# A change to a kernel

A Trainium2 kernel in raw Bass. Each change is traced through the code before it is run; then its result is given, and at the end why.

## The inputs

From the reference program:

~~~python
D_MODEL = 1024
BATCH = 1
SEQ = 256
DEPTH = 1
CONV_WIDTH = 512
CONV_KERNEL = 3
N_HEADS = 8
HEAD_DIM = 64
ATTN_WIDTH = N_HEADS * HEAD_DIM
MOBA_BLOCK = 256
MOBA_TOPK = 3
QUERY_CHUNK = 32
N_GROUPS = 4
EXPERTS_PER_GROUP = 8
N_EXPERTS = N_GROUPS * EXPERTS_PER_GROUP
EXPERT_TOPK = 2
D_EXPERT = 256
LN_EPS = 1e-5
IN_COLS = 3 * CONV_WIDTH + 3 * ATTN_WIDTH + 2 * D_MODEL
SPLITS = [CONV_WIDTH, 2 * CONV_WIDTH, 3 * CONV_WIDTH,
          3 * CONV_WIDTH + ATTN_WIDTH, 3 * CONV_WIDTH + 2 * ATTN_WIDTH,
          3 * CONV_WIDTH + 3 * ATTN_WIDTH, 3 * CONV_WIDTH + 3 * ATTN_WIDTH + D_MODEL]
kernel_name = 'hybrid_conv_moba_hmoe'
_drawn_inputs = setup_inputs
def setup_inputs(seed: int = 0) -> dict:
    key = jax.random.key(seed)
    ks = jax.random.split(key, 16)
    beta = (8.0 * DEPTH) ** -0.25
    nrm = lambda k, shape, sc: jax.random.normal(k, shape, jnp.float32) * sc
    ones = lambda n: jnp.ones((n,), jnp.float32)
    col_scale = jnp.concatenate([
        ones(CONV_WIDTH), ones(CONV_WIDTH), beta * ones(CONV_WIDTH),
        ones(ATTN_WIDTH), ones(ATTN_WIDTH), beta * ones(ATTN_WIDTH), ones(2 * D_MODEL)])
    return {
        'x': nrm(ks[0], (BATCH, SEQ, D_MODEL), 1.0),
        'w_in': nrm(ks[1], (DEPTH, D_MODEL, IN_COLS), D_MODEL ** -0.5) * col_scale,
        'conv_w': nrm(ks[2], (DEPTH, CONV_KERNEL, CONV_WIDTH), CONV_KERNEL ** -0.5),
        'w_out_conv': nrm(ks[3], (DEPTH, CONV_WIDTH, D_MODEL), beta * CONV_WIDTH ** -0.5),
        'w_out_attn': nrm(ks[4], (DEPTH, ATTN_WIDTH, D_MODEL), beta * ATTN_WIDTH ** -0.5),
        'w_o': nrm(ks[5], (DEPTH, D_MODEL, D_MODEL), beta * D_MODEL ** -0.5),
        'ln1_g': 1.0 + nrm(ks[6], (DEPTH, D_MODEL), 0.02),
        'ln1_b': nrm(ks[7], (DEPTH, D_MODEL), 0.02),
        'w_router_group': nrm(ks[8], (DEPTH, D_MODEL, N_GROUPS), D_MODEL ** -0.5),
        'w_router_expert': nrm(ks[9], (DEPTH, D_MODEL, N_EXPERTS), D_MODEL ** -0.5),
        'w_gate': nrm(ks[10], (DEPTH, N_EXPERTS, D_MODEL, D_EXPERT), beta * D_MODEL ** -0.5),
        'w_up': nrm(ks[11], (DEPTH, N_EXPERTS, D_MODEL, D_EXPERT), beta * D_MODEL ** -0.5),
        'w_down': nrm(ks[12], (DEPTH, N_EXPERTS, D_EXPERT, D_MODEL), beta * D_EXPERT ** -0.5),
        'ln2_g': 1.0 + nrm(ks[13], (DEPTH, D_MODEL), 0.02),
        'ln2_b': nrm(ks[14], (DEPTH, D_MODEL), 0.02),
    }
def setup_inputs(seed=0):
    import zlib
    import numpy as np
    out = dict(_drawn_inputs(seed))
    spreads = {}
    factors = {'ln1_b': 2.755, 'ln2_g': 7.51, 'ln2_b': 7.873, 'ln1_g': 2.675}
    for name, (base, spread) in spreads.items():
        noise = np.random.default_rng([zlib.crc32(name.encode()), seed]).standard_normal(out[name].shape)
        drawn = base * np.exp(spread * noise) if base else spread * noise
        out[name] = __import__('jax').numpy.asarray(drawn.astype(out[name].dtype))
    for name, factor in factors.items():
        out[name] = (out[name] * factor).astype(out[name].dtype)
    return out
~~~

## The kernel

This version passes the check below. Parts that the changes do not touch are left out, as marked.

~~~python
import numpy as np
import concourse.bass as bass
from concourse import mybir
from contextlib import ExitStack
F32 = mybir.dt.float32
F32R = mybir.dt.float32r
BF16 = mybir.dt.bfloat16
I32 = mybir.dt.int32
ALU = mybir.AluOpType
ACT = mybir.ActivationFunctionType
AX = mybir.AxisListType
P = 128
SEQ, DM = 256, 1024
TT = SEQ // P
KC = DM // P
CW, AW = 512, 512
CC = CW // P
NH, HD = 8, 64
NG, EPG, DE = 4, 8, 256
NE = NG * EPG
FC = DE // P
QE = 4
NQ = NE // QE
SLOTS = P // QE
NL = NG + NE
EPS = 1e-5
ALPHA = 2.0 ** 0.25
SCALE = HD ** -0.5
MASKED = -1e30
MAX_ROUNDS = NQ + TT * SEQ // SLOTS
N_CONSTS = 12
N_SMALL = 16 * 7
FAR = 1e6
COL_B, COL_C, COL_X, COL_Q, COL_K, COL_V = (CW * i for i in range(6))
COL_GA = 3 * CW + 3 * AW
COL_GB = COL_GA + DM
GRP = 2 * P
NRAW, NSPL = 2, 4
HALF = 512
X1_PARTS = TT
WARM_X, WARM_UNIT, WARM_NORM = 8, 8, 4
WARM_ROUND = 4, 3
def hybrid_block(nc, x, w_in, conv_w, w_out_conv, w_out_attn, w_o, ln1_g, ln1_b,
                 w_router_group, w_router_expert, w_gate, w_up, w_down, ln2_g, ln2_b, out):
    x_v = x[0, :, :].rearrange("(t p) d -> p t d", p=P)
    out_v = out[0, :, :].rearrange("(t p) d -> p t d", p=P)
    win_v = w_in[0, :, :].rearrange("(p k) c -> p k c", k=KC)
    wc_v = w_out_conv[0, :, :].rearrange("(j p) d -> p j d", p=P)
    wa_v = w_out_attn[0, :, :].rearrange("(j p) d -> p j d", p=P)
    wo_v = w_o[0, :, :].rearrange("(j p) d -> p j d", p=P)
    convw_v = conv_w[0, :, :].rearrange("i (j p) -> p j i", p=P)
    gcol_v = ln1_g[0, :].rearrange("(p k) -> p k", k=KC)
# ... lines 53 to 55 left out
    wg_v = w_gate[0, :, :, :].rearrange("e (p k) f -> p e k f", k=KC)
    wu_v = w_up[0, :, :, :].rearrange("e (p k) f -> p e k f", k=KC)
    wd_v = w_down[0, :, :, :].rearrange("e (p j) d -> p e j d", j=FC)
    ctx = ExitStack()
    with ctx:
        def sb(name, shape, dt=F32, where=ctx):
            return where.enter_context(nc.sbuf_tensor(name, shape, dt))
        def sem(name):
            return ctx.enter_context(nc.semaphore(name))
# ... lines 65 to 80 left out
        before = sb("before", [P, P], BF16)
# ... lines 82 to 95 left out
        moments = sb("moments", [P, TT, 2])
        rstd = sb("rstd", [P, TT])
        shift = sb("shift", [P, 1])
# ... lines 99 to 101 left out
        bounds = sb("bounds", [P, 16], I32)
# ... lines 103 to 123 left out
        dn = sb("dn", [P, QE, FC, DM])
# ... lines 125 to 157 left out
        xg = sb("xg", [P, KC, P], where=xg_scope)
        xg_scope.close()
        ys = sb("ys", [P, DM])
# ... lines 161 to 166 left out
        put = sb("put", [P, SEQ])
        sg = sb("sg", [P, DE])
        hs = sb("hs", [P, DE])
        hT = sb("hT", [P, FC, P])
# ... lines 171 to 174 left out
        bank = [ctx.enter_context(nc.psum_tensor(f"bank{i}", [P, HALF], F32)) for i in range(8)]
        gu = [gu0, gu1]
        dn_early = [dn_z, dn_o, dn_x]
        NE_EARLY = len(dn_early)
# ... lines 179 to 181 left out
        small_in = sem("small_in")
        raw_in = [sem(f"raw_in{i}") for i in range(NRAW)]
        ln_in = sem("ln_in")
        gu_in = [sem(f"gu_in{i}") for i in range(2)]
        dn_in = sem("dn_in")
        dn_early_in = sem("dn_early_in")
        ln_row_done = sem("ln_row_done")
        ln2_in = sem("ln2_in")
        ln2_done = sem("ln2_done")
        dn_cols_in = [sem(f"dn_cols_in{i}") for i in range(2)]
        out_done = sem("out_done")
        ident_done = sem("ident_done")
        consts = sem("consts")
        pool_link = sem("pool_link")
        xT_ps = sem("xT_ps")
        xh_done = sem("xh_done")
        xl_done = sem("xl_done")
        hi_done = sem("hi_done")
        lo_done = sem("lo_done")
# ... lines 201 to 223 left out
        shift_done = sem("shift_done")
# ... lines 225 to 236 left out
        routed = sem("routed")
        rank_ps = sem("rank_ps")
        rank_read = sem("rank_read")
        rounds_done = sem("rounds_done")
        y_link = sem("y_link")
        last_normed = sem("last_normed")
        last_done = sem("last_done")
        round_link = sem("round_link")
        bank_free = {b: sem(f"bank_free{b}") for b in (4, 5, 6, 7)}
        pick_done = sem("pick_done")
        xg_ps = sem("xg_ps")
        xg_a = sem("xg_a")
        xg_v = sem("xg_v")
        put_ps = sem("put_ps")
        put_done = sem("put_done")
        gate_ps = sem("gate_ps")
        gu_ps = sem("gu_ps")
        pickw_done = sem("pickw_done")
        sg_done = sem("sg_done")
        hT_ps = sem("hT_ps")
        y_ps = sem("y_ps")
        added = sem("added")
        phase_a = ([("q", 0), ("q", 1), ("k", 0), ("k", 1), ("v", 0), ("v", 1)]
                   + [(n, c) for c in range(CC // 2) for n in ("cc", "cx", "cb")])
        lead = [("ga", 0), ("gb", 0)]
        NA = len(phase_a)
        PB = NA + len(lead)
        JP = KC // 2
        START = {"q": COL_Q, "k": COL_K, "v": COL_V, "cc": COL_C, "cx": COL_X, "cb": COL_B,
# ... lines 266 to 269 left out
        UNITS = 2 * len(sequence)
        U0 = 2 * PB
        UPJ = 8
        UA = 12
        assert U0 % NSPL == 0 and PB % NRAW == 0 and UPJ % NSPL == 0
        def unit(n):
            return sequence[n // 2][0], 2 * sequence[n // 2][1] + n % 2
        def evacuated(n):
            mine = ("q", "k", "v", "cc")
            on_act = unit(n)[0] in mine
            return on_act, sum((unit(m)[0] in mine) == on_act for m in range(n + 1))
        block = ctx.enter_context(nc.Block())
        @block.sync
        def _(sp):
            def load_pair(slot, kind, idx):
# ... lines 285 to 294 left out
                else:
                    for i in range(2):
                        sp.dma_start(dst[:, :, i * P:(i + 1) * P],
                                     wo_v[:, bass.ds(idx * 2 + i, 1), :].rearrange(
                                         "p a (k c) -> p (a k) c", k=KC)).then_inc(s, 16)
            def load_gu(h, q, experts=range(QE), parts=range(2)):
                for c in parts:
                    for e in experts:
                        sp.dma_start(gu[h][:, e, c, :, :],
                                     (wg_v, wu_v)[c][:, bass.ds(q * QE + e, 1), :, :]).then_inc(gu_in[h], 16)
            def load_dn_one(q, e):
                sp.dma_start(dn[:, bass.ds(e, 1), :, :],
                             wd_v[:, bass.ds(q * QE + e, 1), :, :]).then_inc(dn_in, 16)
            def load_dn(q):
                for e in range(QE):
                    load_dn_one(q, e)
            def load_dn_cols(h, q):
                for e in range(QE):
                    sp.dma_start(dn[:, e, :, h * HALF:(h + 1) * HALF],
                                 wd_v[:, q * QE + e, :, h * HALF:(h + 1) * HALF]
                                 ).then_inc(dn_cols_in[h], 16)
            for t in range(TT):
                sp.dma_start(x1[:, t, :], x_v[:, t, :]).then_inc(x_in, 16)
            ahead = [(e, c) for e in range(QE) for c in range(2)]
            for n in range(PB):
                if n >= NRAW:
                    sp.wait_ge(lo_done, 2 * (n - NRAW + 1))
                load_pair(n % NRAW, *sequence[n])
                if n == 1:
                    for dst, src in ((wr[:, :, 0:NG], wrg_v), (wr[:, :, NG:NL], wre_v),
                                     (gcol[:, :], gcol_v), (bcol[:, :], bcol_v),
                                     (convw[:, :, 0], convw_v[:, :, 0]), (convw[:, :, 1], convw_v[:, :, 1]),
                                     (convw[:, :, 2], convw_v[:, :, 2])):
                        sp.dma_start(dst, src, allow_slow_non_contiguous=True).then_inc(small_in, 16)
                if n >= NRAW and n % 3 != 1 and ahead:
                    e, c = ahead.pop(0)
                    sp.dma_start(gu0[:, e, c, :, :], (wg_v, wu_v)[c][:, e, :, :]).then_inc(gu_in[0], 16)
            assert not ahead
            with sp.Fori(0, JP - 1) as j:
# ... lines 334 to 344 left out
            def load_dn_early(i):
                sp.dma_start(dn_early[i][:, :, :], wd_v[:, QE + i, :, :]).then_inc(dn_early_in, 16)
            sp.wait_ge(unit_done, UNITS - 6)
            load_gu(1, 1, [0])
# ... lines 349 to 353 left out
            sp.wait_ge(acc_done, 2 * TT)
            load_gu(1, 1, [2, 3], parts=[1])
            sp.wait_ge(logit_ps, 1)
            load_dn_early(1)
            sp.wait_ge(x1p_done, TT)
            load_dn_early(2)
            sp.wait_ge(rounds_done, 1)
            def through(q):
                return sp.value_load(bounds[0:1, bass.ds(q, 1)], min_val=1, max_val=MAX_ROUNDS)
            over = through(1)
            sp.wait_ge(gate_ps, over)
            load_gu(0, 2, parts=[0])
            sp.wait_ge(y_ps, 2 * over)
            for e in range(NE_EARLY, QE):
                load_dn_one(1, e)
            load_gu(0, 2, parts=[1])
            sp.wait_ge(y_ps, 2 * through(2))
            for i, v in enumerate((ln1_g, ln1_b)):
                sp.dma_start(ln_row[0:1, i, :], v[0:1, :]).then_inc(ln_in, 16)
            load_dn(2)
            def load_quad(h, q):
                sp.wait_ge(gu_ps, through(q - 1))
                load_gu(h, q)
                sp.wait_ge(y_ps, 2 * through(q))
                load_dn(q)
            for q in range(3, NQ - 1):
                load_quad(q % 2, q)
            sp.wait_ge(gu_ps, through(NQ - 2))
            load_gu((NQ - 1) % 2, NQ - 1)
            sp.wait_ge(y_ps, 2 * through(NQ - 1))
            for h in range(2):
                load_dn_cols(h, NQ - 1)
            for t in range(TT):
                for h in range(2):
                    cols = slice(h * HALF, (h + 1) * HALF)
                    if (t, h) == (TT - 1, 1):
                        sp.wait_ge(last_done, 1)
                    else:
                        sp.wait_ge(x1_done, X1_PARTS + 2 * t + h + 1)
                    sp.dma_start(out_v[:, t, cols], result[:, t, cols]).then_inc(out_done, 16)
            sp.wait_ge(out_done, 16 * 2 * TT)
        @block.gpsimd
        def _(pool):
            linked = [0]
            def link(ins):
                linked[0] += 1
                ins.then_inc(pool_link, 1)
                pool.wait_ge(pool_link, linked[0])
            def const(ins):
                ins.then_inc(consts, 1)
# ... lines 404 to 448 left out
            pool.wait_ge(ln2_in, 32)
            for i, v in enumerate((lng, lnb)):
                pool.partition_broadcast(v[:, :], ln_row[0:1, i, :]).then_inc(ln2_done, 1)
            for t in range(TT):
                pool.wait_ge(moment_done, TT + t + 1)
                pool.tensor_tensor(rstd[:, t:t + 1], moments[:, t, 1:2], half_neg[:, 0:1],
                                   ALU.pow).then_inc(rstd_done, 1)
            pool.wait_ge(rstd_done, 2 * TT)
            t = TT - 1
            link(pool.tensor_tensor(shift[:, 0:1], moments[:, t, 0:1], rstd[:, t:t + 1], ALU.mult))
            pool.tensor_scalar(shift[:, 0:1], shift[:, 0:1], -1.0, None,
                               ALU.mult).then_inc(shift_done, 1)
            cols = slice(HALF, DM)
            pool.wait_ge(ln2_done, 2)
            pool.wait_ge(last_normed, 1)
            link(pool.tensor_tensor(result[:, 1, cols], result[:, 1, cols], lng[:, cols], ALU.mult))
            pool.tensor_tensor(result[:, 1, cols], result[:, 1, cols], lnb[:, cols],
                               ALU.add).then_inc(last_done, 1)
        @block.scalar
        def _(act):
            def high(n, j=None):
                pair, s, more = n // 2, n % NSPL, 0 if j is None else j
                if n % 2 == 0:
                    act.wait_ge(raw_in[pair % NRAW], more * 16 * UPJ // NRAW + 32 * (pair // NRAW + 1))
                if n >= NSPL:
                    by_pair = n % 2 == 0 and unit(n - NSPL)[0] == "v"
                    act.wait_ge(unit_done, more * UPJ + n - NSPL + 1 + by_pair)
                act.activation(wh[:, s, :].rearrange("p (k c) -> p k c", k=KC),
                               raw[:, pair % NRAW, :].rearrange("p (k c) -> p k c", k=KC)
                               [:, :, n % 2 * P:(n % 2 + 1) * P], ACT.Copy).then_inc(hi_done, 1)
            def attention(i):
                c = i // 3
                if i % 3 == 0 and 1 <= c <= CC:
                    for j in range(2):
# ... lines 483 to 485 left out
                        act.activation(pT[:, j, :, :],
                                       bank[2 + j][:, 0:3 * P].rearrange("p (b q) -> p b q", b=3),
                                       ACT.Copy).then_inc(pT_done, 1)
                if i % 3 == 0 and c < CC:
                    for j in range(2):
# ... lines 491 to 496 left out
                if i % 3 == 2 and 1 <= c <= CC:
                    act.wait_ge(pv_ps, c)
                    act.activation(oh[:, c - 1, :], bank[6 + (c - 1) % 2][:, 0:SEQ],
                                   ACT.Copy).then_inc(oh_done, 1)
            for b in range(KC // 2):
                act.wait_ge(xT_ps, b + 1)
                act.activation(xh[:, 2 * b:2 * b + 2, :],
                               bank[b][:, :].rearrange("p (k s) -> p k s", k=2),
                               ACT.Copy).then_inc(xh_done, 1)
            for n in range(NSPL):
                high(n)
            for n in range(U0):
# ... lines 509 to 514 left out
                if kind == "q":
                    act.activation(qT[:, c, :], src, ACT.Copy, scale=SCALE).then_inc(evac_a, 1)
                elif kind == "k":
                    act.activation(kT[:, c, :], src, ACT.Copy).then_inc(evac_a, 1)
                elif kind == "v":
                    act.activation(vv[:, n % 2, c // 2 * GRP:(c // 2 + 1) * GRP], src,
                                   ACT.Copy).then_inc(evac_a, 1)
                elif kind == "cc":
                    if c >= 2:
                        act.wait_ge(evac_v, evacuated(n - 4)[1])
                    act.activation(cc_t[:, c % 2, :], src, ACT.Copy).then_inc(evac_a, 1)
                high(n + NSPL)
                if kind == "cb":
                    act.wait_ge(z_done, c + 1)
                    act.activation(zh[:, c, :], z_t[:, :], ACT.Copy).then_inc(zh_done, 1)
            def gates():
                for m in range(2):
                    act.activation(sig[:, m, :], bank[4 + m][:, :], ACT.Sigmoid).then_inc(sig_done, 1)
            def y_high(j, m):
                act.wait_ge(y_done, 2 * j + m + 1)
                act.activation(yh[:, m, :], yt[:, m, :], ACT.Copy).then_inc(yh_done, 1)
            act.wait_ge(unit_done, U0)
            gates()
# ... lines 538 to 547 left out
            for t in range(TT):
                for h in range(2):
                    act.wait_ge(acc_done, 2 * t + h + 1)
                    act.activation(x1[:, t, h * HALF:(h + 1) * HALF], bank[2 * t + h][:, :],
                                   ACT.Copy).then_inc(z_sb[t], 1)
            for b in (4, 5, 6):
                t, g = (b - 4) // 2, b % 2
                act.wait_ge(x1T_ps, b - 3)
                act.activation(x1T[:, g * KC // 2:(g + 1) * KC // 2, t * P:(t + 1) * P],
                               bank[b][:, :].rearrange("p (k s) -> p k s", s=P),
                               ACT.Copy).then_inc(bank_free[b], 1)
            act.wait_ge(neg_mean_done, 1)
            for t in range(TT):
                act.wait_ge(z_sb[t], 2)
                act.activation(x1p[:, t, :, :], x1[:, t, :].rearrange("q (p k) -> q k p", k=KC), ACT.Identity,
                               scale=rstd[:, t:t + 1], bias=neg_mean[:, t:t + 1]).then_inc(x1p_done, 1)
            def take_gathered(n):
                act.wait_ge(xg_ps, 2 * n - 1)
                for k in range(KC // 2):
                    ins = act.activation(xg[:, k, :], bank[4][:, k * P:(k + 1) * P], ACT.Identity,
                                         scale=gcol[:, k:k + 1], bias=bcol[:, k:k + 1])
                ins.then_inc(xg_a, 1)
            def compute(n):
                act.wait_ge(gu_ps, n)
                act.activation(sg[:, :], bank[6][:, 0:DE], ACT.Sigmoid).then_inc(sg_done, 1)
                act.wait_ge(put_ps, n)
                act.activation(put[:, :], bank[7][:, SEQ:2 * SEQ], ACT.Copy).then_inc(put_done, 1)
                act.wait_ge(hT_ps, n)
                act.activation(hT[:, :, :], bank[7][:, 0:SEQ].rearrange("p (j s) -> p j s", j=FC),
                               ACT.Copy).then_inc(bank_free[7], 1)
                act.wait_ge(y_ps, 2 * n - 1)
                act.activation(ys[:, 0:HALF], bank[4][:, :], ACT.Copy).then_inc(bank_free[4], 1)
            act.wait_ge(gexp_in, 1)
            act.activation(e_out, e_in, ACT.Exp).then_inc(gexp_done, 1)
            take_gathered(1)
            act.wait_ge(rounds_done, 1)
            last = act.value_load(bounds[0:1, NQ + 1:NQ + 2], min_val=NQ - 1, max_val=MAX_ROUNDS)
            act.wait_ge(pickw_done, TT)
            with act.Fori(0, last) as c:
                compute(c + 1)
                take_gathered(c + 2)
            compute(last + 1)
            act.wait_ge(shift_done, 1)
            act.activation(result[:, 1, HALF:DM], bank[3][:, :], ACT.Identity, scale=rstd[:, 1:2],
                           bias=shift[:, 0:1]).then_inc(last_normed, 1)
        @block.vector
        def _(dve):
            linked = [0]
            def link(ins):
                linked[0] += 1
                ins.then_inc(dve_link, 1)
                dve.wait_ge(dve_link, linked[0])
            def low(n, j=None):
                pair, s, more = n // 2, n % NSPL, 0 if j is None else j
                dve.wait_ge(hi_done, more * UPJ + n + 1)
                dve.tensor_tensor(wl[:, s, :].rearrange("p (k c) -> p k c", k=KC),
                                  raw[:, pair % NRAW, :].rearrange("p (k c) -> p k c", k=KC)
                                  [:, :, n % 2 * P:(n % 2 + 1) * P],
                                  wh[:, s, :].bitcast(F32).rearrange("p (k c) -> p k c", k=KC),
                                  ALU.subtract).then_inc(lo_done, 1)
            def attention(i):
                c = i // 3
                if i % 3 == 0 and c < CC:
# ... lines 611 to 618 left out
                    for j in range(2):
                        dve.wait_ge(score_sb, 2 * c + j + 1)
                        dve.tensor_reduce(nmax[:, j, 0:1], sc[:, j, 0, :], AX.X, ALU.max, negate=True)
                        dve.tensor_reduce(nmax[:, j, 1:2], sc[:, j, 1:3, :], AX.XY, ALU.max,
                                          negate=True).then_inc(nmax_done, 1)
                if i % 3 == 1 and c < CC:
                    dve.wait_ge(exp_done, 2 * c + 2)
# ... lines 626 to 677 left out
            def y_chunk(j, m):
                dve.wait_ge(unit_done, UPJ * j + U0 + m + 1)
                dve.wait_ge(sig_done, 2 * j + m + 1)
                dve.tensor_tensor(sig[:, m, :], sig[:, m, :], bank[6 + m][:, :],
                                  ALU.mult).then_inc(y_link, 1)
                dve.wait_ge(y_link, 2 * j + m + 1)
                dve.tensor_tensor(yt[:, m, :], sig[:, m, 0:SEQ], sig[:, m, SEQ:2 * SEQ],
                                  ALU.add).then_inc(y_done, 1)
            def y_low(j, m):
                dve.wait_ge(yh_done, 2 * j + m + 1)
                dve.tensor_tensor(yl[:, m, :], yt[:, m, :], yh[:, m, :].bitcast(F32),
                                  ALU.subtract).then_inc(yl_done, 1)
# ... lines 690 to 700 left out
            def variance(t):
                link(dve.bn_aggr(moments[:, t, :], stats[:, t, :, :]))
                dve.tensor_scalar(moments[:, t, 1:2], moments[:, t, 1:2], EPS, None,
                                  ALU.add).then_inc(moment_done, 1)
# ... lines 705 to 713 left out
            dve.tensor_copy(x1T[:, KC // 2:KC, P:2 * P],
                            bank[7][:, :].rearrange("p (k s) -> p k s", s=P)).then_inc(bank_free[7], 1)
            dve.wait_ge(rstd_done, 2)
            dve.scalar_tensor_tensor(neg_mean[:, :], moments[:, :, 0], -1.0, rstd[:, :],
# ... lines 718 to 723 left out
            link(ins)
            def over(v, n):
                return v.unsqueeze(2).to_broadcast([P, TT, n])
            def first_max(v, key, n, top, eq, hot, scratch, op=ALU.is_equal):
                link(dve.tensor_reduce(top, v, AX.X, ALU.max))
                for t in range(TT):
                    ins = dve.scalar_tensor_tensor(eq[:, t, :], v[:, t, :], top[:, t:t + 1], key,
                                                   ALU.is_ge, ALU.mult)
                link(ins)
                link(dve.tensor_reduce(scratch, eq, AX.X, ALU.max))
                link(dve.tensor_tensor(hot, eq, over(scratch, n), op))
# ... lines 735 to 761 left out
            rf, ri = rounds_f[0:1, :, :], rounds_i[0:1, 0, 0:NQ]
            dve.tensor_reduce(rf[:, 0, NQ:2 * NQ], counts, AX.X, ALU.max).then_inc(rank_read, 1)
            link(dve.tensor_scalar(rank[:, :, :], rank[:, :, :], -FAR, None, ALU.add))
            def pick_slots(quad):
                for t in range(TT):
                    dve.tensor_tensor(pick[:, t, :, :],
                                      slot_id[:, :].unsqueeze(1).to_broadcast([P, QE, SLOTS]),
                                      rank[:, t, bass.ds(quad * QE, QE)].unsqueeze(2).to_broadcast(
                                          [P, QE, SLOTS]), ALU.is_equal).then_inc(pick_done, 1)
            pick_slots(0)
            link(dve.tensor_scalar(ri, rf[:, 0, NQ:2 * NQ], float(SLOTS - 1), None, ALU.add))
# ... lines 773 to 783 left out
            dve.tensor_scalar(bounds[0:1, NQ + 1:NQ + 2], rf[:, 3, 2 * NQ - 1:2 * NQ], -1.0, None, ALU.add)
            dve.tensor_copy(bounds[0:1, 0:NQ + 1], rf[:, 3, NQ - 1:2 * NQ]).then_inc(rounds_done, 1)
            def take_gathered(n):
                dve.wait_ge(xg_ps, 2 * n)
                for k in range(KC // 2, KC):
                    ins = dve.tensor_scalar(xg[:, k, :], bank[5][:, k % 4 * P:(k % 4 + 1) * P],
                                            gcol[:, k:k + 1], bcol[:, k:k + 1], ALU.mult, ALU.add)
                ins.then_inc(xg_v, 1)
# ... lines 792 to 799 left out
            link(dve.tensor_tensor(comb[:, :, :], comb[:, :, :], part, ALU.add))
            def weigh_slots(n, quad):
                dve.wait_ge(pick_done, 2 * n)
                for t in range(TT):
                    dve.tensor_tensor(pickw[:, t, :, :], pick[:, t, :, :],
                                      comb[:, t, bass.ds(quad * QE, QE)].unsqueeze(2).to_broadcast(
                                          [P, QE, SLOTS]), ALU.mult).then_inc(pickw_done, 1)
                dve.tensor_scalar(rank[:, :, bass.ds(quad * QE, QE)], rank[:, :, bass.ds(quad * QE, QE)],
                                  float(-SLOTS), None, ALU.add).then_inc(round_link, 1)
            def compute(c, coming):
                dve.wait_ge(round_link, 2 * c + 1)
                dve.wait_ge(pickw_done, 2 * c + 2)
                pick_slots(coming)
                dve.wait_ge(sg_done, c + 1)
                dve.tensor_tensor(hs[:, :], sg[:, :], bank[6][:, 0:DE],
                                  ALU.mult).then_inc(round_link, 1)
                dve.wait_ge(round_link, 2 * c + 2)
                dve.tensor_tensor(hs[:, :], hs[:, :], bank[6][:, DE:2 * DE],
                                  ALU.mult).then_inc(bank_free[6], 1)
                dve.wait_ge(y_ps, 2 * c + 2)
                dve.tensor_copy(ys[:, HALF:DM], bank[5][:, :]).then_inc(bank_free[5], 1)
            weigh_slots(1, 0)
            dve.wait_ge(rounds_done, 1)
            total = dve.value_load(bounds[0:1, NQ:NQ + 1], min_val=NQ, max_val=MAX_ROUNDS)
            last = dve.value_load(bounds[0:1, NQ + 1:NQ + 2], min_val=NQ - 1, max_val=MAX_ROUNDS)
            with dve.Fori(0, last) as c:
                coming = dve.value_load(quad_of[0:1, bass.ds(c + 1, 1)], min_val=0, max_val=NQ - 1)
                compute(c, coming)
                take_gathered(c + 2)
                weigh_slots(c + 2, coming)
            compute(last, NQ - 1)
            dve.wait_ge(added, 4 * total + 2)
            for t in range(TT):
                dve.bn_stats(stats[:, t, 0, :], bank[2 * t][:, :])
            for t in range(TT):
                dve.wait_ge(added, 4 * total + 3 + t)
                link(dve.bn_stats(stats[:, t, 1, :], bank[2 * t + 1][:, :]))
                variance(t)
            dve.wait_ge(ln2_done, 2)
            for t in range(TT):
                halves = [(h, slice(h * HALF, (h + 1) * HALF)) for h in range(2 - t)]
                for h, cols in halves:
                    ins = dve.scalar_tensor_tensor(result[:, t, cols], bank[2 * t + h][:, :], moments[:, t, 0:1],
                                                   lng[:, cols], ALU.subtract, ALU.mult)
                link(ins)
                dve.wait_ge(rstd_done, TT + t + 1)
                for h, cols in halves:
                    dve.scalar_tensor_tensor(result[:, t, cols], result[:, t, cols], rstd[:, t:t + 1],
                                             lnb[:, cols], ALU.mult, ALU.add).then_inc(x1_done, 1)
        @block.tensor
        def _(pe):
            def low_words(n):
                s = n % NSPL
                return (wh[:, s, :].rearrange("p (k c) -> p k c", k=KC),
                        wl[:, s, :].rearrange("p (k c) -> p k c", k=KC))
            def product(dst, n, ks, high_in, low_in):
                h, l = low_words(n)
                for i, k in enumerate(ks):
                    if n == 0 and k % 2 == 0:
                        pe.wait_ge(xl_done, k // 2 + 1)
                    for w, v in ((h, high_in), (h, low_in), (l, high_in)):
                        mm = pe.matmul(dst, w[:, k, :], v[:, i, :], start=(i == 0 and w is h and v is high_in),
                                       stop=(i == len(ks) - 1 and w is l))
                return mm
            def seed(over_zeros):
                for t in range(TT):
                    for h in range(2):
                        mm = pe.matmul(bank[2 * t + h][:, :], alpha_i[:, :],
                                       (x1n if over_zeros else x1)[:, t, h * HALF:(h + 1) * HALF],
                                       start=not over_zeros, stop=True, skip_group_check=True)
                        if over_zeros:
                            mm.then_inc(added, 1)
            def attention(i):
                c = i // 3
# ... lines 874 to 882 left out
                if i % 3 == 0 and c < CC:
# ... lines 884 to 888 left out
                    for j in range(2):
                        hp = slice(HD * j, HD * (j + 1))
                        pe.matmul(bank[j][:, P:3 * P], qT[hp, c, P:SEQ], kT[hp, c, :],
                                  start=True, stop=True).then_inc(score_ps, 1)
                if i % 3 == 2 and 1 <= c <= CC:
                    d = c - 1
# ... lines 895 to 904 left out
                    mm.then_inc(pv_ps, 1)
            def stay_warm(n, b=7):
                for _ in range(n):
                    pe.matmul(bank[b][:, 0:P], ident[:, :], ident[:, :], start=True, stop=True)
# ... lines 909 to 918 left out
            for n in range(U0):
# ... lines 920 to 930 left out
                if n < 2 * NA:
                    if n >= 2:
                        on_act, count = evacuated(n - 2)
                        pe.wait_ge(evac_a if on_act else evac_v, count)
                    dst = bank[4 + n % 2][:, 0:SEQ]
                else:
                    on_act, count = evacuated(2 * NA - 1 - (n == 2 * NA))
                    if c < 2 and kind == "ga":
                        pe.wait_ge(evac_a if on_act else evac_v, count)
                    half = 0 if kind == "ga" else 1
                    dst = bank[4 + n % 2][:, half * SEQ:(half + 1) * SEQ]
# ... lines 942 to 954 left out
            def branches(j, m):
                pe.wait_ge(lo_done, UPJ * j + U0 + m + 1)
                product(bank[6 + m][:, 0:SEQ], U0 + m, range(CC), zh, zl)
                product(bank[6 + m][:, SEQ:2 * SEQ], U0 + m, range(CC, KC), oh, ol).then_inc(unit_done, 1)
            def merge(j, m, at, final=False):
                n = U0 + at + m
                pe.wait_ge(lo_done, UPJ * j + n + 1)
# ... lines 962 to 996 left out
            def transpose_tile(t):
                pe.wait_ge(z_sb[t], 2)
                for k in range(KC):
                    mm = pe.transpose(bank[4 + 2 * t + k // 4][:, (k % 4) * P:(k % 4 + 1) * P],
                                      x1[:, t, k::KC], ident[:, :])
                    if k % 4 == 3:
                        mm.then_inc(x1T_ps, 1)
            def logits(t, g):
                pe.wait_ge(bank_free[4 + 2 * t + g], 1)
                for k in range(g * KC // 2, (g + 1) * KC // 2):
                    mm = pe.matmul(bank[4][:, t * NL:(t + 1) * NL], x1T[:, k, t * P:(t + 1) * P],
                                   wr[:, k, 0:NL], start=(k == 0), stop=(k == KC - 1), skip_group_check=True)
                return mm
# ... lines 1010 to 1027 left out
            pe.matmul(bank[5][:, TT * NE:(TT + 1) * NE], ones_b[:, :], second,
                      start=False, stop=True).then_inc(rank_ps, 1)
            def gather(c):
                pe.wait_ge(pick_done, 2 * c + 2)
                for k in range(KC):
                    for t in range(TT):
                        mm = pe.matmul(bank[4 + k // 4][:, (k % 4) * P:(k % 4 + 1) * P], x1p[:, t, k, :],
                                       pick[:, t, :, :].rearrange("p e s -> p (e s)"),
                                       start=(t == 0), stop=(t == TT - 1))
                    if k % 4 == 3:
                        mm.then_inc(xg_ps, 1)
            pe.wait_ge(rank_read, 1)
            pe.wait_ge(x1p_done, TT)
            gather(0)
            pe.wait_ge(rounds_done, 1)
            def dn_loaded(q):
                pe.wait_ge(dn_in, 16 * (QE * (q + 1) - (NE_EARLY if q >= 1 else 0)))
                if q == 1:
                    pe.wait_ge(dn_early_in, 16 * NE_EARLY)
            def dn_of(q, e):
                return dn_early[e] if q == 1 and e < NE_EARLY else dn[:, e, :, :]
            def quad(q, first, half, loads, in_columns):
                    w = gu[half]
                    end = pe.value_load(bounds[0:1, q + 1:q + 2], min_val=1, max_val=MAX_ROUNDS)
                    with pe.Fori(first, end) as c:
                        pe.wait_ge(xg_a, c + 1)
                        pe.wait_ge(bank_free[6], c + 1)
                        pe.wait_ge(gu_in[half], 2 * QE * 16 * loads)
                        passes = [slice(0, 1), slice(1, 2)] if q == 0 else [slice(0, 2)]
                        for part in passes:
                            for k in range(KC):
                                if k == KC // 2:
                                    pe.wait_ge(xg_v, c + 1)
                                for e in range(QE):
                                    g = slice(SLOTS * e, SLOTS * (e + 1))
                                    mm = pe.matmul(bank[6][g, part.start * DE:part.stop * DE], xg[:, k, g],
                                                   w[:, e, part, k, :],
                                                   start=(k == 0), stop=(k == KC - 1), skip_group_check=True)
                            mm.then_inc(gu_ps if part.stop == 2 else gate_ps, 1)
                        pe.wait_ge(bank_free[7], c + 1)
                        pe.wait_ge(pickw_done, 2 * c + 2)
                        for t in range(TT):
                            mm = pe.transpose(bank[7][:, SEQ + t * P:SEQ + (t + 1) * P],
                                              pickw[:, t, :, :].rearrange("p e s -> p (e s)"), ident[:, :])
                        mm.then_inc(put_ps, 1)
                        stay_warm(WARM_ROUND[0], 5)
                        pe.wait_ge(bank_free[6], c + 2)
                        pe.wait_ge(put_done, c + 1)
                        for j in range(FC):
                            mm = pe.transpose(bank[7][:, j * P:(j + 1) * P], hs[:, j::FC],
                                              ident[:, :])
                        mm.then_inc(hT_ps, 1)
                        stay_warm(WARM_ROUND[1], 5)
                        pe.wait_ge(bank_free[7], c + 2)
                        for h in range(2):
                            if in_columns:
                                pe.wait_ge(dn_cols_in[h], QE * 16)
                            elif h == 0:
                                dn_loaded(q)
                            for j in range(FC):
                                for e in range(QE):
                                    g = slice(SLOTS * e, SLOTS * (e + 1))
                                    mm = pe.matmul(bank[4 + h][g, :], hT[:, j, g],
                                                   dn_of(q, e)[:, j, h * HALF:(h + 1) * HALF],
                                                   start=(j == 0), stop=(j == FC - 1))
                            mm.then_inc(y_ps, 1)
                        for h in range(2):
                            pe.wait_ge(bank_free[4 + h], c + 2)
                            for t in range(TT):
                                pe.matmul(bank[2 * t + h][:, :], put[:, t * P:(t + 1) * P],
                                          ys[:, h * HALF:(h + 1) * HALF], start=False, stop=True,
                                          skip_group_check=True).then_inc(added, 1)
                        gather(c + 1)
                    return end
            begin = 0
            for q in range(NQ):
                begin = quad(q, begin, q % 2, q // 2 + 1, q == NQ - 1)
                if q == 4:
                    pe.wait_ge(x1_done, X1_PARTS)
                    seed(True)
_INS = ['x', 'w_in', 'conv_w', 'w_out_conv', 'w_out_attn', 'w_o', 'ln1_g', 'ln1_b',
        'w_router_group', 'w_router_expert', 'w_gate', 'w_up', 'w_down', 'ln2_g', 'ln2_b']
def kernel(**inputs):
# ... lines 1111 to 1116 left out
    for name in _INS:
        a = _np.ascontiguousarray(inputs[name])
        arrays[f"in_{name}"] = a
        args.append(nc.dram_tensor(f"in_{name}", a.shape, _mybir.dt.from_np(a.dtype),
                                   kind="ExternalInput").ap())
    args.append(nc.dram_tensor("out_0", (1, SEQ, DM), _mybir.dt.float32, kind="ExternalOutput").ap())
# ... lines 1123 to 1126 left out
~~~

## The check

Each version is built for the chip and then run in the instruction-level simulator with its race detector on. The run must end, and the outputs must be finite and agree with the reference within bounds. A version can fail by a data race, a semaphore race, a deadlock, NaN or inf, wrong values, a read of memory that it has not written, or a refusal by the build. The simulator fills memory that was never written with NaN and refuses most reads of bytes that still belong to an earlier tile. The race detector takes semaphore waits and drains, with what follows from them, as order. Queue order serves between TensorE's matmuls and transposes, except in the row-tile case below; on another engine it does not order a compute instruction's write after an earlier compute instruction's read, whatever the distance. It also counts as data races, when nothing orders them, two engines on one PSUM bank and 32-partition quadrant, reads included; two matmuls from different row tiles of one tiling mode into one bank and quadrant; and two Pool instructions in which different Q7 cores both read or both write the same 16 partitions, the cores being counted from each operand's start partition. A wait on an engine's compute instruction covers its earlier compute instructions. Most reads of SBUF or PSUM bytes last written under another tensor's name are refused, padding included.

## Change 1, to the kernel above

~~~diff
--- before.py
+++ after.py
@@ -38,8 +38,11 @@
 NRAW, NSPL = 2, 4
 HALF = 512
 X1_PARTS = TT
+Y_PIECES = ((4, 0, HALF), (5, HALF, HALF + HALF // 2), (6, HALF + HALF // 2, DM))
+NY = len(Y_PIECES)
 WARM_X, WARM_UNIT, WARM_NORM = 8, 8, 4
 WARM_ROUND = 4, 3
+WARM_LAST = 12
 def hybrid_block(nc, x, w_in, conv_w, w_out_conv, w_out_attn, w_o, ln1_g, ln1_b,
                  w_router_group, w_router_expert, w_gate, w_up, w_down, ln2_g, ln2_b, out):
     x_v = x[0, :, :].rearrange("(t p) d -> p t d", p=P)
@@ -188,7 +191,8 @@
         ln_row_done = sem("ln_row_done")
         ln2_in = sem("ln2_in")
         ln2_done = sem("ln2_done")
-        dn_cols_in = [sem(f"dn_cols_in{i}") for i in range(2)]
+        dn_cols_in = [sem(f"dn_cols_in{i}") for i in range(NY)]
+        last_gu_in = [[sem(f"last_gu_in{c}{e}") for e in range(QE)] for c in range(2)]
         out_done = sem("out_done")
         ident_done = sem("ident_done")
         consts = sem("consts")
@@ -243,6 +247,7 @@
         last_done = sem("last_done")
         round_link = sem("round_link")
         bank_free = {b: sem(f"bank_free{b}") for b in (4, 5, 6, 7)}
+        y_taken = [sem(f"y_taken{i}") for i in range(NY)]
         pick_done = sem("pick_done")
         xg_ps = sem("xg_ps")
         xg_a = sem("xg_a")
@@ -308,11 +313,14 @@
             def load_dn(q):
                 for e in range(QE):
                     load_dn_one(q, e)
-            def load_dn_cols(h, q):
+            def load_dn_cols(i, q):
+                _, lo, hi = Y_PIECES[i]
                 for e in range(QE):
-                    sp.dma_start(dn[:, e, :, h * HALF:(h + 1) * HALF],
-                                 wd_v[:, q * QE + e, :, h * HALF:(h + 1) * HALF]
-                                 ).then_inc(dn_cols_in[h], 16)
+                    sp.dma_start(dn[:, e, :, lo:hi], wd_v[:, q * QE + e, :, lo:hi]).then_inc(dn_cols_in[i], 16)
+            def load_last_gu(c):
+                for e in range(QE):
+                    sp.dma_start(gu[(NQ - 1) % 2][:, e, c, :, :],
+                                 (wg_v, wu_v)[c][:, (NQ - 1) * QE + e, :, :]).then_inc(last_gu_in[c][e], 16)
             for t in range(TT):
                 sp.dma_start(x1[:, t, :], x_v[:, t, :]).then_inc(x_in, 16)
             ahead = [(e, c) for e in range(QE) for c in range(2)]
@@ -363,26 +371,27 @@
             over = through(1)
             sp.wait_ge(gate_ps, over)
             load_gu(0, 2, parts=[0])
-            sp.wait_ge(y_ps, 2 * over)
+            sp.wait_ge(y_ps, NY * over)
             for e in range(NE_EARLY, QE):
                 load_dn_one(1, e)
             load_gu(0, 2, parts=[1])
-            sp.wait_ge(y_ps, 2 * through(2))
+            sp.wait_ge(y_ps, NY * through(2))
             for i, v in enumerate((ln1_g, ln1_b)):
                 sp.dma_start(ln_row[0:1, i, :], v[0:1, :]).then_inc(ln_in, 16)
             load_dn(2)
             def load_quad(h, q):
                 sp.wait_ge(gu_ps, through(q - 1))
                 load_gu(h, q)
-                sp.wait_ge(y_ps, 2 * through(q))
+                sp.wait_ge(y_ps, NY * through(q))
                 load_dn(q)
             for q in range(3, NQ - 1):
                 load_quad(q % 2, q)
             sp.wait_ge(gu_ps, through(NQ - 2))
-            load_gu((NQ - 1) % 2, NQ - 1)
-            sp.wait_ge(y_ps, 2 * through(NQ - 1))
-            for h in range(2):
-                load_dn_cols(h, NQ - 1)
+            for c in range(2):
+                load_last_gu(c)
+            sp.wait_ge(y_ps, NY * through(NQ - 1))
+            for i in range(NY):
+                load_dn_cols(i, NQ - 1)
             for t in range(TT):
                 for h in range(2):
                     cols = slice(h * HALF, (h + 1) * HALF)
@@ -455,9 +464,8 @@
                                    ALU.pow).then_inc(rstd_done, 1)
             pool.wait_ge(rstd_done, 2 * TT)
             t = TT - 1
-            link(pool.tensor_tensor(shift[:, 0:1], moments[:, t, 0:1], rstd[:, t:t + 1], ALU.mult))
-            pool.tensor_scalar(shift[:, 0:1], shift[:, 0:1], -1.0, None,
-                               ALU.mult).then_inc(shift_done, 1)
+            pool.tensor_scalar(shift[:, 0:1], moments[:, t, 0:1], rstd[:, t:t + 1], -1.0,
+                               ALU.mult, ALU.mult).then_inc(shift_done, 1)
             cols = slice(HALF, DM)
             pool.wait_ge(ln2_done, 2)
             pool.wait_ge(last_normed, 1)
@@ -568,15 +576,17 @@
                                          scale=gcol[:, k:k + 1], bias=bcol[:, k:k + 1])
                 ins.then_inc(xg_a, 1)
             def compute(n):
-                act.wait_ge(gu_ps, n)
+                act.wait_ge(gate_ps, n)
                 act.activation(sg[:, :], bank[6][:, 0:DE], ACT.Sigmoid).then_inc(sg_done, 1)
                 act.wait_ge(put_ps, n)
                 act.activation(put[:, :], bank[7][:, SEQ:2 * SEQ], ACT.Copy).then_inc(put_done, 1)
                 act.wait_ge(hT_ps, n)
                 act.activation(hT[:, :, :], bank[7][:, 0:SEQ].rearrange("p (j s) -> p j s", j=FC),
                                ACT.Copy).then_inc(bank_free[7], 1)
-                act.wait_ge(y_ps, 2 * n - 1)
-                act.activation(ys[:, 0:HALF], bank[4][:, :], ACT.Copy).then_inc(bank_free[4], 1)
+                for i in (0, 2):
+                    b, lo, hi = Y_PIECES[i]
+                    act.wait_ge(y_ps, NY * n - (NY - 1) + i)
+                    act.activation(ys[:, lo:hi], bank[b][:, 0:hi - lo], ACT.Copy).then_inc(y_taken[i], 1)
             act.wait_ge(gexp_in, 1)
             act.activation(e_out, e_in, ACT.Exp).then_inc(gexp_done, 1)
             take_gathered(1)
@@ -814,13 +824,14 @@
                 dve.tensor_tensor(hs[:, :], sg[:, :], bank[6][:, 0:DE],
                                   ALU.mult).then_inc(round_link, 1)
                 dve.wait_ge(round_link, 2 * c + 2)
+                dve.wait_ge(gu_ps, c + 1)
                 dve.tensor_tensor(hs[:, :], hs[:, :], bank[6][:, DE:2 * DE],
                                   ALU.mult).then_inc(bank_free[6], 1)
-                dve.wait_ge(y_ps, 2 * c + 2)
-                dve.tensor_copy(ys[:, HALF:DM], bank[5][:, :]).then_inc(bank_free[5], 1)
+                b, lo, hi = Y_PIECES[1]
+                dve.wait_ge(y_ps, NY * c + 2)
+                dve.tensor_copy(ys[:, lo:hi], bank[b][:, 0:hi - lo]).then_inc(y_taken[1], 1)
             weigh_slots(1, 0)
             dve.wait_ge(rounds_done, 1)
-            total = dve.value_load(bounds[0:1, NQ:NQ + 1], min_val=NQ, max_val=MAX_ROUNDS)
             last = dve.value_load(bounds[0:1, NQ + 1:NQ + 2], min_val=NQ - 1, max_val=MAX_ROUNDS)
             with dve.Fori(0, last) as c:
                 coming = dve.value_load(quad_of[0:1, bass.ds(c + 1, 1)], min_val=0, max_val=NQ - 1)
@@ -828,11 +839,12 @@
                 take_gathered(c + 2)
                 weigh_slots(c + 2, coming)
             compute(last, NQ - 1)
-            dve.wait_ge(added, 4 * total + 2)
-            for t in range(TT):
+            first = 2 * TT + TT * NY * last
+            for t in range(TT):
+                dve.wait_ge(added, first + t + 1)
                 dve.bn_stats(stats[:, t, 0, :], bank[2 * t][:, :])
             for t in range(TT):
-                dve.wait_ge(added, 4 * total + 3 + t)
+                dve.wait_ge(added, first + TT * (NY - 1) + t + 1)
                 link(dve.bn_stats(stats[:, t, 1, :], bank[2 * t + 1][:, :]))
                 variance(t)
             dve.wait_ge(ln2_done, 2)
@@ -1046,24 +1058,30 @@
                     pe.wait_ge(dn_early_in, 16 * NE_EARLY)
             def dn_of(q, e):
                 return dn_early[e] if q == 1 and e < NE_EARLY else dn[:, e, :, :]
-            def quad(q, first, half, loads, in_columns):
+            def quad(q, first, half, loads, last_quad):
                     w = gu[half]
                     end = pe.value_load(bounds[0:1, q + 1:q + 2], min_val=1, max_val=MAX_ROUNDS)
                     with pe.Fori(first, end) as c:
                         pe.wait_ge(xg_a, c + 1)
                         pe.wait_ge(bank_free[6], c + 1)
-                        pe.wait_ge(gu_in[half], 2 * QE * 16 * loads)
-                        passes = [slice(0, 1), slice(1, 2)] if q == 0 else [slice(0, 2)]
-                        for part in passes:
+                        if not last_quad:
+                            pe.wait_ge(gu_in[half], 2 * QE * 16 * loads)
+                        for part in range(2):
+                            if last_quad:
+                                pe.wait_ge(bank_free[7], c + 1)
+                                for e in range(QE):
+                                    pe.wait_ge(last_gu_in[part][e], 16)
+                                    if e < QE - 1:
+                                        stay_warm(WARM_LAST)
                             for k in range(KC):
                                 if k == KC // 2:
                                     pe.wait_ge(xg_v, c + 1)
                                 for e in range(QE):
                                     g = slice(SLOTS * e, SLOTS * (e + 1))
-                                    mm = pe.matmul(bank[6][g, part.start * DE:part.stop * DE], xg[:, k, g],
+                                    mm = pe.matmul(bank[6][g, part * DE:(part + 1) * DE], xg[:, k, g],
                                                    w[:, e, part, k, :],
                                                    start=(k == 0), stop=(k == KC - 1), skip_group_check=True)
-                            mm.then_inc(gu_ps if part.stop == 2 else gate_ps, 1)
+                            mm.then_inc(gu_ps if part else gate_ps, 1)
                         pe.wait_ge(bank_free[7], c + 1)
                         pe.wait_ge(pickw_done, 2 * c + 2)
                         for t in range(TT):
@@ -1079,24 +1097,35 @@
                         mm.then_inc(hT_ps, 1)
                         stay_warm(WARM_ROUND[1], 5)
                         pe.wait_ge(bank_free[7], c + 2)
-                        for h in range(2):
-                            if in_columns:
-                                pe.wait_ge(dn_cols_in[h], QE * 16)
-                            elif h == 0:
+                        def down(i):
+                            b, lo, hi = Y_PIECES[i]
+                            if last_quad:
+                                pe.wait_ge(dn_cols_in[i], QE * 16)
+                            elif i == 0:
                                 dn_loaded(q)
                             for j in range(FC):
                                 for e in range(QE):
                                     g = slice(SLOTS * e, SLOTS * (e + 1))
-                                    mm = pe.matmul(bank[4 + h][g, :], hT[:, j, g],
-                                                   dn_of(q, e)[:, j, h * HALF:(h + 1) * HALF],
+                                    mm = pe.matmul(bank[b][g, 0:hi - lo], hT[:, j, g], dn_of(q, e)[:, j, lo:hi],
                                                    start=(j == 0), stop=(j == FC - 1))
                             mm.then_inc(y_ps, 1)
-                        for h in range(2):
-                            pe.wait_ge(bank_free[4 + h], c + 2)
+                        def scatter(i):
+                            _, lo, hi = Y_PIECES[i]
+                            pe.wait_ge(y_taken[i], c + 1)
                             for t in range(TT):
-                                pe.matmul(bank[2 * t + h][:, :], put[:, t * P:(t + 1) * P],
-                                          ys[:, h * HALF:(h + 1) * HALF], start=False, stop=True,
+                                pe.matmul(bank[2 * t + lo // HALF][:, lo % HALF:lo % HALF + hi - lo],
+                                          put[:, t * P:(t + 1) * P], ys[:, lo:hi], start=False, stop=True,
                                           skip_group_check=True).then_inc(added, 1)
+                        down(0)
+                        down(1)
+                        if last_quad:
+                            scatter(0)
+                            down(2)
+                        else:
+                            down(2)
+                            scatter(0)
+                        scatter(1)
+                        scatter(2)
                         gather(c + 1)
                     return end
             begin = 0
~~~

### Trace

1. The diff, hunk by hunk.
 - Constants: `Y_PIECES` gives (bank 4, cols 0:512), (bank 5, 512:768) and (bank 6, 768:1024); `NY` = 3 and `WARM_LAST` = 12.
 - Semaphores: `dn_cols_in` becomes three, and `last_gu_in` (2×4) and `y_taken` (3) are new.
 - SP: `load_dn_cols` goes by piece, `load_last_gu` increments one semaphore per (part, expert), and `y_ps` waits scale by 3.
 - Pool: `shift` is made by one `tensor_scalar` instead of two linked instructions.
 - ACT `compute`: the sigmoid waits on `gate_ps` instead of `gu_ps`; ys pieces 0 and 2 come from banks 4 and 6.
 - DVE `compute`: a `gu_ps` wait is put before the second multiply; ys piece 1 comes from bank 5. The final `added` thresholds change.
 - PE `quad`: gate and up are always two passes over bank 6; the last quad gets per-expert waits and `stay_warm` on bank 7; `down`/`scatter` work on three pieces.

2. SP counts. Each round now gives three `y_ps` increments, so `NY * over` with `over = through(1)` means that quad 0 has finished its down products. `gate_ps` now counts in every round, where it counted only for `q == 0`. The wait `gate_ps >= over` is still met at the gate pass of quad 0's last round, because PE alone increments it in order. `load_last_gu` follows `sp.wait_ge(gu_ps, through(NQ - 2))`, which is bounds[6], the end of quad 5, the previous user of `gu[1]`. Each `last_gu_in[part][e]` receives one DMA of 16 and is waited at 16, so that closes.

3. Pool `shift`. The operands are `moments[:, t, 0:1]` with pointer scalar `rstd[:, t:t + 1]` and immediate -1.0, all in SBUF. `pool.wait_ge(rstd_done, 2 * TT)` precedes it and covers both the `pow` results and, through them, the moments. The removed `link` served only the removed second instruction.

4. Does bank 6 hold the new down piece safely? In round c PE waits `bank_free[6], c + 2` before the hT transposes. The count starts at 1 from the x1T copy, and round c's second DVE multiply makes it c+2. `down(2)` therefore writes bank 6 after the last reader of gate and up. ACT reads the piece at `NY * n - (NY - 1) + 2` = 3n, met after `down(2)`. `scatter(2)` waits `y_taken[2], c + 1`, so the next round's gate pass follows ACT's read.

5. Banks 4 and 5. ACT takes piece 0 at y_ps 3n−2 and DVE takes piece 1 at 3c+2; with n = c+1 the values are 1 and 2 in round 0, and 4 and 5 in round 1. `gather(c + 1)` rewrites both banks after `scatter(0)` and `scatter(1)` have waited for `y_taken`. While DVE reads bank 5, PE is on bank 6 or on banks 0 to 3. This holds.

6. `ys` and the final counts. The seed over zeros gives 4 to `added` and each round gives 6. With `first = 2 * TT + TT * NY * last`, the last round raises it to first+1 and +2 (banks 0, 2), then +3 to +6 (banks 1, 3, twice). The second statistics wait for first+5 and first+6, when banks 1 and 3 are complete. A later round's ys write follows its own `y_ps`, which PE raises after the earlier scatter reads.

7. `stay_warm(WARM_LAST)` writes bank 7, cols 0:128, after `bank_free[7], c + 1`. That is the previous round's hT copy, which ACT performs after the put copy. In this round ACT does not read bank 7 before `put_ps`. It closes for both parts.

8. Now the gate pass against its readers. PE, part 0, ends with `mm.then_inc(gu_ps if part else gate_ps, 1)` and writes `bank[6][g, 0:256]`. Part 1 then writes `bank[6][g, 256:512]`. Does PE wait for ACT between the two? In round 0 (`last_quad` false) the only wait inside part 1 is `pe.wait_ge(xg_v, c + 1)`, already satisfied in part 0. In the last quad the additions are `bank_free[7], c + 1` and `last_gu_in[1][e]`; none depends on `sg_done`.

9. ACT in round 0 runs `act.wait_ge(gate_ps, n)` with n = 1, then `act.activation(sg[:, :], bank[6][:, 0:DE], ACT.Sigmoid)`. That read covers all 128 partitions of bank 6. After gate_ps = 1, PE proceeds at once with 8 × 4 up matmuls into the same bank over the four quadrants. The columns differ (0:256 against 256:512), but the bank and quadrants are the same. The Trainium skill's page "PSUM — Partial Sum Buffer" says that a TensorE write and a ScalarE read on one bank and quadrant collide even at disjoint columns, and should be guarded by bank and quadrant.

10. Could some other line order them? Before the change ACT waited `gu_ps`, raised only after the second pass, even where `q == 0` split the passes; that guard has gone. The new `dve.wait_ge(gu_ps, c + 1)` guards only DVE's second multiply. DVE's first multiply, `sg[:, :], bank[6][:, 0:DE]`, waits only `sg_done` and earlier links, so it too reads bank 6 with no order against part 1. The next PE wait on these readers is `bank_free[6], c + 2`, after all the up matmuls. Nothing orders either pair.

11. A middle round and the last. At c = 5, gate_ps = 6 releases ACT while PE starts part 1 of round 5, the same picture. In the last quad the `last_gu_in[1]` waits and warm matmuls may delay part 1 in time, yet they add no order against ACT. The fault is present in every round, first in round 0.

12. Weighing. The counts, `y_taken` guards, warm matmuls and final statistics close. The sigmoid's read of bank 6 beside the up-projection matmuls is unordered on every schedule, and DVE's first multiply repeats it. The values themselves would come out right, and no wait is left unsatisfied. The left-out lines do not bear on this pair, since PE's loop and both readers are printed whole. The forecast is that the race detector will report a PSUM bank conflict on `bank6` between PE and ACT in the first round.

Verdict before the run: it fails with a data race (chance of passing: 4 in 100).

### Result

The version failed with a data race.

~~~text
PsumBankConflict: PSUM bank conflict (core 0): Activation READ(bank6) and the earlier PE WRITE(bank6) both use PSUM bank 6, partitions 0-31, and nothing orders them: the earlier instruction is PE instruction #1446 and engine Activation is only synchronized with PE instructions through #1437.
Prior Instruction I-2697 :  PE Matmult out=[dt.float32@bank6_set+256:[[512, 32], [1, 256]]] in=[dt.float32@gu0_set+2560:[[16384, 128], [1, 256]], dt.float32@xg_set+256:[[1024, 128], [1, 32]]] start_tensor_calc=False stop_tensor_calc=False tile_size=(128, 32) tile_position=(0, 0) 
Current Instruction I-804 : ACT Activation wait:S[gate_ps]>=R[Activation_tmp_801] out=[dt.float32@sg_set:[[256, 128], [1, 256]]] in=[dt.float32@bank6_set:[[512, 128], [1, 256]], 0, 1, 0] func=ActivationFunctionType.Sigmoid  update:S[sg_done]++1
~~~

## Trying a fix

Steps 8 to 10 already found this fault. The pair is ACT's sigmoid on bank6 after `gate_ps` and PE #1446, the `bank6_set+256` up matmul; ACT knows PE only through #1437. The repair moves up to another bank, keeping both the early sigmoid and DVE's first multiply.

~~~diff
--- before.py
+++ after.py
@@ -826,5 +826,5 @@
                 dve.wait_ge(round_link, 2 * c + 2)
                 dve.wait_ge(gu_ps, c + 1)
-                dve.tensor_tensor(hs[:, :], hs[:, :], bank[6][:, DE:2 * DE],
+                dve.tensor_tensor(hs[:, :], hs[:, :], bank[5][:, DE:2 * DE],
                                   ALU.mult).then_inc(bank_free[6], 1)
                 b, lo, hi = Y_PIECES[1]
@@ -1079,5 +1079,5 @@
                                 for e in range(QE):
                                     g = slice(SLOTS * e, SLOTS * (e + 1))
-                                    mm = pe.matmul(bank[6][g, part * DE:(part + 1) * DE], xg[:, k, g],
+                                    mm = pe.matmul(bank[6 - part][g, part * DE:(part + 1) * DE], xg[:, k, g],
                                                    w[:, e, part, k, :],
                                                    start=(k == 0), stop=(k == KC - 1), skip_group_check=True)
@@ -1089,5 +1089,5 @@
                                               pickw[:, t, :, :].rearrange("p e s -> p (e s)"), ident[:, :])
                         mm.then_inc(put_ps, 1)
-                        stay_warm(WARM_ROUND[0], 5)
+                        stay_warm(WARM_ROUND[0], 4)
                         pe.wait_ge(bank_free[6], c + 2)
                         pe.wait_ge(put_done, c + 1)
~~~

Up now fills bank 5, whose gathered data DVE has taken by the `xg_v` wait in part 0. DVE's second multiply raises `bank_free[6]`, and PE waits for it before `down(1)` rewrites bank 5. The first warm matmuls move to bank 4, free since `xg_a`; otherwise they would collide with that multiply. The second ones follow the wait. No count or allocation changes. The remaining risk is a fault further on, such as the new Pool `tensor_scalar` or the final counts. Chance of passing: 88 in 100.

The patched version passed the check.

The run confirms that the simulator finds no fault once up is in bank 5; the patched version was not run on a chip. The patch cures the fault: the sigmoid and DVE's first multiply share no bank with the up pass, and no wait is added. It keeps the early sigmoid and gives up no part of the change. No run tested the move of the first warm matmuls to bank 4 alone.

## Why change 1 failed

The deciding rule is in the message and on the Trainium skill's page "PSUM — Partial Sum Buffer": two engines on one bank and quadrant collide, disjoint columns included. The page measures error 1004 and wrong read data, so on a chip an overlap in time would do the same (not run here). Before the change `act.wait_ge(gu_ps, n)` protected the reads, although quad 0 already used two passes.

The trace in hindsight. Steps 8 to 10 decided it: the up pass into bank 6 has no wait on ACT's sigmoid.

Step 12 is false for a chip in "The values themselves would come out right": the PSUM page measures that colliding reads mostly return wrong data.

These numbers recount: 3n for piece 2, 6 increments of `added` per round, first+5 and first+6, gate_ps = 6 at c = 5.

The second pair, DVE's first multiply on bank 6 against part 1, is not named by the message. The patched version does not have it, since part 1 then writes bank 5. Its pass also supports, in the simulator, the counts closed in steps 2 to 7.

To carry over. When a reader's wait is moved to an earlier semaphore so that it overlaps the next matmul pass, check whether that pass writes the same PSUM bank and quadrants, even at other columns. If it does, and no other wait orders the two, the move removed the only order between them.
